# A change to a kernel

A Trainium2 kernel in raw Bass. Each change is traced through the code before it is run; then its result is given, and at the end why.

## The inputs

From the reference program:

~~~python
D_MODEL = 1024
BATCH = 1
SEQ = 256
DEPTH = 1
N_HEADS = 8
QK_NOPE_DIM = 64
QK_ROPE_DIM = 32
V_HEAD_DIM = 64
Q_LORA_RANK = 256
KV_LORA_RANK = 128
ATTN_WIDTH = N_HEADS * V_HEAD_DIM
CONV_WIDTH = 512
CONV_K = 3
N_BRANCH = 2
BRANCH_WIDTH = 512
D_FF = 2816
N_SUB = 3
ROPE_THETA = 10000.0
Q_BLOCK = 128
EPS = 1e-6
IN_COLS = Q_LORA_RANK + KV_LORA_RANK + QK_ROPE_DIM + 3 * CONV_WIDTH + N_BRANCH * D_MODEL
GRID_W = 64
HEAD_DIM_A = 128
N_Q_HEADS_A = 8
N_KV_HEADS_A = 2
HEAD_DIM_B = 64
N_HEADS_PER_DIL = 4
DIL_PAIRS = ((128, 1), (512, 4), (2048, 16))
N_HEADS_B = N_HEADS_PER_DIL * len(DIL_PAIRS)
BAND_BLOCK = 64
N_REL_BUCKETS = 32
REL_MAX_DIST = 1024
D_FF_2 = 4 * D_MODEL
D_PLE = 256
NORM_EPS = 1e-6
NEG_INF = -1e30
SPLIT_SIZES = (
    N_Q_HEADS_A * HEAD_DIM_A,
    N_KV_HEADS_A * HEAD_DIM_A,
    N_KV_HEADS_A * HEAD_DIM_A,
    N_HEADS_B * HEAD_DIM_B,
    N_HEADS_B * HEAD_DIM_B,
    N_HEADS_B * HEAD_DIM_B,
    D_MODEL,
    D_MODEL,
)
def setup_inputs(seed=0):
    out = dict(first_inputs(seed))
    for name, value in second_inputs(seed + 1).items():
        if name != "x":
            out[name + "_2"] = value
    return out
def setup_inputs(seed=0):
    import zlib
    import numpy as np
    out = dict(_drawn_inputs(seed))
    spreads = {}
    factors = {'b_ada': 2.871,
     'q_a_norm': 8.0,
     'kv_a_norm': 8.0,
     'q_norm_nope': 8.0,
     'k_norm_nope': 8.0,
     'q_norm_rope': 8.0,
     'k_norm_rope': 8.0,
     'norm_mix_g_2': 7.644,
     'b_gate_2': 21.684,
     'q_norm_g_2': 8.0,
     'k_norm_g_2': 8.0,
     'norm_ple_g_2': 200.0,
     'norm_mlp_g_2': 5.835,
     'p_2': 3.428,
     'w_ple_gate_2': 4.888,
     'w_ple_2': 3.437}
    for name, (base, spread) in spreads.items():
        noise = np.random.default_rng([zlib.crc32(name.encode()), seed]).standard_normal(out[name].shape)
        drawn = base * np.exp(spread * noise) if base else spread * noise
        out[name] = __import__('jax').numpy.asarray(drawn.astype(out[name].dtype))
    for name, factor in factors.items():
        out[name] = (out[name] * factor).astype(out[name].dtype)
    return out
~~~

## The kernel

This version passes the check below. Parts that the changes do not touch are left out, as marked.

~~~python
from contextlib import ExitStack
import concourse.bass as bass
from concourse import mybir
F32 = mybir.dt.float32
F32R = mybir.dt.float32r
I32 = mybir.dt.int32
ALU = mybir.AluOpType
ACT = mybir.ActivationFunctionType
AX = mybir.AxisListType
P = 128
S = 256
T = S // P
D = 1024
KD = D // P
N = 512
EPS = 1e-6
UNIT = 4 * N
SLOTS = 3
D_FF = 2816
FG = 256
GROUPS = D_FF // FG
D_FF_2 = 4096
GROUPS_2 = D_FF_2 // N
# ... lines 24 to 31 left out
HB, DB, NG = 4, 64, 3
A_SCALE = float(DA) ** -0.5
B_SCALE = float(DB) ** -0.5
ZB = NG * HB * DB
# ... lines 36 to 38 left out
RUN = 2 * P
# ... lines 40 to 43 left out
PAIRS = KD
ADA_FIRST = 2 * KD
# ... lines 46 to 51 stand in the diff
PIECES = (0, 3, 1, 2)
U_FFN = (0, 59)
# ... lines 54 to 56 left out
U_WOB, U_WOA, U_WO2, U_FF, U_PLE, U_PGATE = 114, 115, 119, 123, 153, 156
# ... lines 58 to 84 left out
def build(nc, A, out):
    ctx = ExitStack()
    with ctx:
        def sb(name, shape, dt=F32):
            return ctx.enter_context(nc.sbuf_tensor(name, shape, dt))
        signals = {}
        def sig(name):
            if name not in signals:
                signals[name] = ctx.enter_context(nc.semaphore(name))
            return signals[name]
        raw = sb("raw", [P, SLOTS, UNIT])
        whi = sb("whi", [P, SLOTS, UNIT], F32R)
        wlo = sb("wlo", [P, SLOTS, UNIT], F32R)
        ada = sb("ada", [P, 3, D])
        x = sb("x", [P, T, D])
        hT = sb("hT", [P, 2, KD, S], F32R)
# ... lines 101 to 132 left out
        silu = shaped(sp.take(T * N), "p (t n) -> p t n", t=T)
        hid = shaped(sp.take(T * N), "p (t n) -> p t n", t=T)
# ... lines 135 to 143 left out
        YP = ctx.enter_context(nc.psum_tensor("YP", [P, 4 * N], F32))
        GP = ctx.enter_context(nc.psum_tensor("GP", [P, 2 * N], F32))
        TP = ctx.enter_context(nc.psum_tensor("TP", [P, 2 * N], F32))
        def bank(ps, n):
            return ps[:, n * N:(n + 1) * N]
        def pair(ps, n=0):
            return ps[:, n * N:(n + 2) * N].rearrange("p (t n) -> p t n", t=2)
# ... lines 151 to 177 left out
        def group_out(i):
            return pair(TP) if isinstance(i, int) and i == 0 else pair(GP)
# ... lines 180 to 182 left out
        w_hi, w_lo, w_used = sig("unit_hi"), sig("unit_lo"), sig("unit_used")
# ... lines 184 to 195 left out
        hT_hi, hT_lo = hT[:, 0], hT[:, 1]
        def two(n0, k):
            hi = bT[:, n0:n0 + k * S].rearrange("p (k s) -> p k s", k=k)
            lo = bT[:, n0 + k * S:n0 + 2 * k * S].rearrange("p (k s) -> p k s", k=k)
            return hi, lo
        hidT = two(0, 4)
# ... lines 202 to 265 left out
        turn = shaped(sp.take(2 * T * 16), "p (u t r) -> p u t r", u=2, t=T)
# ... lines 267 to 367 left out
        def _(pe):
            def passes(out_ap, xT, k, t, slot, at, width, start, stop):
                return passes_of(out_ap, xT, k, t, whi[:, slot, at:at + width], wlo[:, slot, at:at + width], start, stop)
            def passes_of(out_ap, xT, k, t, hi, lo, start, stop):
                tok = slice(t * P, (t + 1) * P)
# ... lines 373 to 378 stand in the diff
                        pe.wait_ge(w_lo, u + k // 4 + 1)
                    if each is not None:
                        pe.wait_ge(sig(each[0]), each[1] + k + 1)
                    for t in range(T):
                        last = passes(outs[t][:, 0:width], xT, k, t, (u + k // 4) % SLOTS, (k % 4) * N, width,
# ... lines 384 to 386 left out
            def rows_unit(v, slot, xT, k0, nk, start, stop, js=(0, 1)):
                pe.wait_ge(w_lo, v + 1)
                for j in js:
                    for t in range(T):
                        for n in range(2):
                            last = passes(bank(YP, 2 * t + n), xT, k0 + j, t, slot, (2 * j + n) * N, N,
                                          start and j == 0, stop and j == 1)
                if 1 in js:
                    last.then_inc(w_used, 1)
# ... lines 396 to 420 left out
            def project_first(phase, u, outs, insert, width=N, ahead=False):
                for t in range(T):
                    if phase == 1:
                        pe.wait_ge(sig("bvec_set"), t + 1)
                    for k in range(KD):
# ... lines 426 to 445 left out
                        if t == T - 1 and k % 4 == 3:
                            last.then_inc(sig("first_up") if ahead and k == KD - 1 else w_used, 1)
# ... lines 448 to 461 left out
            def project_tiles(u, xT, nk, outs, phase=None, at=None):
                for t in range(T):
                    for k in range(nk):
                        if t == 0 and k % 4 == 0:
                            pe.wait_ge(w_lo, u + k // 4 + 1)
                        if t == T - 1 and k == at:
                            turn_tile(phase, 0)
                        last = passes(outs[t], xT, k, t, (u + k // 4) % SLOTS, k % 4 * N, N, k == 0, k == nk - 1)
# ... lines 470 to 477 left out
                last.then_inc(sig("bvec"), 1)
            def swiglu(f, u0):
# ... lines 480 to 511 stand in the diff
                    if k:
                        pe.wait_ge(sig("piece_lo"), FIRST - 1 + k)
                    pe.wait_ge(sig("h0"), k + 1)
                    for i, g in enumerate(PIECES if k == 0 else range(FIRST)):
                        if k == 0 and i < FIRST - 1:
                            pe.wait_ge(sig("piece_lo"), i + 1)
                        elif k == 0:
                            pe.wait_ge(w_lo, 1)
                        elif i == 2:
# ... lines 521 to 523 left out
                        if k == KD - 1 and g == FIRST - 1:
# ... lines 525 to 528 left out
                        if k == KD - 1 and g < FIRST - 1:
                            last.then_inc(sig("first_up"), 1)
                    last.then_inc(w_used, 1)
                def first_turns(i):
                    pe.wait_ge(hid_ready, i + 1)
# ... lines 534 to 538 left out
                def first_rows(i):
                    pe.wait_ge(hidT_ready, i + 1)
                    rows_unit(KD + i, (KD + i) % SLOTS, first_hidT(i), 0, 2, i == 0, False)
                if f == 0:
                    for k in range(KD):
                        first_up(k)
                    first_turns(1)
                    pe.wait_ge(hid_ready, 3)
                    first_rows(0)
                    first_turns(2)
                    first_rows(1)
# ... lines 550 to 568 stand in the diff
                return [bank(ps, 0), bank(ps, 1)]
            Y01, Y23, G01, T01 = ([bank(YP, 0), bank(YP, 1)], [bank(YP, 2), bank(YP, 3)],
                                  halves(GP), halves(TP))
            x_hl = (hT_hi, hT_lo)
            pe.wait_ge(sig("c_loaded"), 16)
            pe.wait_ge(sig("ones_set"), 1)
            for n in range(2):
                last = nc.tensor.matmul(bank(GP, n), ones[0:1, :], c_row[:, n * N:(n + 1) * N], start=True, stop=True)
# ... lines 577 to 653 left out
            def some_chunks(a, b, waits):
                for m in range(a, b):
# ... lines 656 to 662 left out
                    for t in range(T):
                        for at, name, value in waits:
# ... lines 665 to 780 left out
            def class_passes(out_ap, k, t, slot, at, width):
                x_hi, x_lo = [classes(v[:, k, :])[:, t, :] for v in x_hl]
                hi, lo = whi[:, slot, at:at + width], wlo[:, slot, at:at + width]
# ... lines 784 to 830 left out
            def turn_z(r):
# ... lines 832 to 837 left out
                src, at = (zq, 2 * r * P) if r < 4 else (zkv, 0) if r == 4 else (zb, 2 * (r - 5) * P)
# ... lines 839 to 893 left out
            def values_b(s):
# ... lines 895 to 900 left out
                for j, (g, k) in enumerate(((0, 0), (0, 1), (1, t), (2, t))):
                    at = 2 * ZB + (g * HB + h) * DB
# ... lines 903 to 974 left out
            for k in range(KD):
# ... lines 976 to 980 left out
                for t in range(T):
                    last = passes(bank(GP, t), mT2, k, t, (U_WO2 + k // 4) % SLOTS, k % 4 * N, N, k == 0, k == KD - 1)
                if k % 4 == 3:
                    last.then_inc(w_used, 1)
            project_tiles(U_WO2 + 2, mT2, KD, T01, 4, 4)
            hid_ready, hidT_ready, past = sig("hid"), sig("hidT"), 2 * GROUPS
# ... lines 987 to 1005 stand in the diff
            def ff_turn():
                pe.wait_ge(hid_ready, past + 2)
                for k in range(4):
                    for t in range(T):
                        last = nc.tensor.transpose(TP[:, k * S + t * P:k * S + (t + 1) * P],
                                                   hid[:, t, k * P:(k + 1) * P], ident[:, :])
                last.then_inc(sig("hid_turned"), 1)
            def ff_down(c, half, v, slot):
                pe.wait_ge(hidT_ready, c * 2 + (past + half + 1))
                rows_unit(v, slot, hidT, 2 * half, 2, isinstance(c, int) and (c, half) == (0, 0), False)
            project_first(4, U_FF, [bank(TP, 0), bank(TP, 1)], (0, 4))
            ff_up(1, 0, U_FF + 2, (U_FF + 2) % SLOTS, True)
            ff_down(0, 0, U_FF + 3, (U_FF + 3) % SLOTS)
            ff_down(0, 1, U_FF + 4, (U_FF + 4) % SLOTS)
            ff_up(1, 1, U_FF + 5, (U_FF + 5) % SLOTS)
            with pe.Fori(0, 2) as m:
                for r in range(3):
                    v = U_FF + 6 + 4 * r
                    for half in range(2):
                        ff_down(m * 3 + (1 + r), half, m * 12 + (v + half), (v + half) % SLOTS)
                    for half in range(2):
# ... lines 1027 to 1033 stand in the diff
                for k in range(2):
                    last = passes(bank(GP, t), pT, k, t, U_PLE % SLOTS, (2 * k + n) * N, N, k == 0, k == 1)
                if (t, n) == by_half[-1]:
# ... lines 1037 to 1039 left out
            ff_down(GROUPS_2 - 1, 0, U_PLE + 1, (U_PLE + 1) % SLOTS)
            pe.wait_ge(hidT_ready, past + 2 * GROUPS_2)
            pe.wait_ge(sig("ple_copied"), 4)
            last_rows([U_PLE + 2], hidT, 5, 2)
# ... lines 1044 to 1055 left out
        def _(act):
            def hi(q, slot):
# ... lines 1058 to 1061 left out
                nc.scalar.activation(whi[:, slot, :], raw[:, slot, :], ACT.Copy).then_inc(w_hi, 1)
# ... lines 1063 to 1093 left out
            def scaled_hi(name, ready, base, ps, dst, n, gain, first=0):
                for k in range(first, n):
                    act.wait_ge(sig(ready), base + k // 2 + 1)
# ... lines 1097 to 1107 left out
            def copy(dst, src, name):
                nc.scalar.activation(dst, src, ACT.Copy).then_inc(sig(name), 1)
            def bias_copy(g, ps):
                act.wait_ge(sig("bvec"), g + 1)
                n = min(SPAN, RUNS * RUN - g * SPAN)
                copy(bvec[0:HB, g * SPAN:g * SPAN + n], ps[0:HB, 0:n], "bvec_set")
# ... lines 1114 to 1118 left out
            def first_h(k):
# ... lines 1120 to 1122 left out
                                     scale=modA[:, k:k + 1]).then_inc(sig("hy_ready0"), 1)
                act.wait_ge(sig("hy_ready0"), k + 1)
# ... lines 1125 to 1143 stand in the diff
                    if i < FIRST - 1:
                        act.wait_ge(sig("first_up"), i + 1)
                    else:
                        act.wait_ge(w_used, KD)
                    if i >= 2:
                        act.wait_ge(sig("hid"), i - 1)
                    nc.scalar.activation(first_silu[i], first_banks[i][:, :, 0:FG], ACT.Silu).then_inc(sig("silu"), 1)
                def first_hi(i):
                    act.wait_ge(sig("hid_turned"), i + 1)
                    nc.scalar.activation(first_hidT(i)[0], first_turn(i).rearrange("p (k s) -> p k s", k=2),
                                         ACT.Copy).then_inc(sig("hidT_hi"), 1)
                if f == 0:
# ... lines 1156 to 1161 left out
                    first_silu_of(FIRST - 1)
# ... lines 1163 to 1168 left out
                    act.wait_ge(sig("angles"), 1)
                    nc.scalar.activation(ang[:, :, :, :], ang[:, :, :, :], ACT.Sin).then_inc(sig("sines"), 1)
# ... lines 1171 to 1186 stand in the diff
                with act.Fori(6, 8) as i:
                    group(i)
                spread_gate(2 * f)
                with act.Fori(8, GROUPS - 1) as i:
# ... lines 1191 to 1198 stand in the diff
                    hi(*c)
            act.dma_start(c_row, A["c"]).then_inc(sig("c_loaded"), 16)
# ... lines 1201 to 1203 left out
            nc.scalar.activation(nm[:, 0:1], ones[:, 0:1], ACT.Silu)
# ... lines 1205 to 1208 left out
            nc.scalar.activation(c_act[:, :], GP[:, :], ACT.Silu).then_inc(sig("c_act"), 1)
# ... lines 1210 to 1216 left out
            def first_hi_piece(i):
                c = slice(PIECES[i] * N, (PIECES[i] + 1) * N)
                nc.scalar.activation(whi[:, 0, c], raw[:, 0, c], ACT.Copy)\
                    .then_inc(sig("piece_hi") if i < FIRST - 1 else w_hi, 1)
# ... lines 1221 to 1302 left out
            for t in range(T):
# ... lines 1304 to 1309 left out
                nc.scalar.activation(Kn[:, t, :, 0:NOPE], bank(GP, t).rearrange("p (h d) -> p h d", h=H),
                                     ACT.Copy).then_inc(sig("k_in"), 1)
            nc.scalar.activation(Qn[:, :, :, NOPE:QK], TP[:, 0:2 * 256].rearrange("p (t h d) -> p t h d", t=T, h=H),
                                 ACT.Copy).then_inc(sig("q_in"), 1)
# ... lines 1314 to 1325 left out
            nc.scalar.activation(gates[:, :, 0:N], pair(YP, 2), ACT.Sigmoid).then_inc(sig("gate_set"), 1)
# ... lines 1327 to 1337 left out
            nc.scalar.activation(gates[:, :, N:2 * N], pair(GP), ACT.Sigmoid).then_inc(sig("gate_set"), 1)
# ... lines 1339 to 1408 left out
            nc.scalar.activation(ahead_hi, ahead_raw, ACT.Copy).then_inc(sig("v_in"), 1)
# ... lines 1410 to 1536 left out
            his(122, U_FF + 1)
            gained(4, 0, "mlp")
            his(U_FF + 1, U_FF + 2)
            gained(4, 1, "mlp")
            his(U_FF + 2, U_FF + 3)
# ... lines 1542 to 1544 left out
            square(4, 0, 1)
            def unit_at(v, m=0):
                hi(m * 4 + v // SLOTS, v % SLOTS)
# ... lines 1548 to 1554 stand in the diff
                     "hidT_hi")
# ... lines 1556 to 1564 stand in the diff
            square(4, 1, 1)
            ff_cross(1, 0, U_FF + 3)
            unit_at(U_FF + 5)
            act.wait_ge(w_used, U_FF + 4)
            ff_hi(1, 0)
            unit_at(U_FF + 6)
            unit_at(U_FF + 7)
            act.wait_ge(sig("last_loaded"), 32)
            copy(pT[0][:, :, :], pT32[:, :, :], "pT_hi")
            with act.Fori(0, 2) as m:
                for r in range(3):
                    v = U_FF + 6 + 4 * r
# ... lines 1577 to 1635 left out
        def _(dve):
# ... lines 1637 to 1646 left out
            def lo(q, slot):
# ... lines 1648 to 1715 left out
            def modulate(phase, sub):
                b0 = COLS["b_ada"][0] + 24 * sub
                link(nc.vector.tensor_tensor(mod[:, 24 * sub:24 * sub + 16], mod[:, 24 * sub:24 * sub + 16],
                                             cols[:, b0:b0 + 16], ALU.add))
                link(nc.vector.scalar_tensor_tensor(modA[:, :], mod[:, 24 * sub + 8:24 * sub + 16], 1.0,
                                                    col("norm_w", KD * sub, KD), ALU.add, ALU.mult))
                nc.vector.tensor_scalar(modA[:, :], modA[:, :], 1.0 / RS_SCALE, None, ALU.mult)\
                    .then_inc(sig("mod_ready"), 1)
            def split(phase, t, ks):
                for k in ks:
# ... lines 1726 to 1732 left out
                    else:
                        dve.wait_ge(sig(f"hy_ready{t}"), ready(phase, t, k))
                        link(nc.vector.tensor_copy(hT_hi[:, k, tok(t)], hy[:, k, tok(t)]))
                        nc.vector.tensor_tensor(hT_lo[:, k, tok(t)], hy[:, k, tok(t)], hT_hi[:, k, tok(t)].bitcast(F32),
                                                ALU.subtract).then_inc(sig(f"h{t}"), 1)
# ... lines 1738 to 1743 left out
            def scaled_lo(name, ready, base, ps, dst, n, gain, first=0):
                for k in range(first, n):
                    dve.wait_ge(sig(ready), base + k - k % 2 + 2)
# ... lines 1747 to 1824 left out
            def axial_tables():
                dve.wait_ge(sig("table_loaded"), 48)
                cosx, sinx = tabs_a[:, 0], tabs_a[:, 1]
                for w, name in ((1, "ka"), (0, "qa")):
# ... lines 1829 to 1833 left out
                            nc.vector.tensor_tensor(tabs_a[:, 2 * w + 1, t, a], g[:, o:o + 32], sinx[:, t, a], ALU.mult)
                        ins = nc.vector.tensor_tensor(tabs_a[:, 2 * w, t, :], g[:, :], cosx[:, t, :], ALU.mult)
# ... lines 1836 to 1850 stand in the diff
                    return [(i + (base + 2 + j) // SLOTS, (base + 2 + j) % SLOTS) for j in range(3)]
                per = RING4 if f == 0 else RING
                ada0 = ADA_FIRST + RING4 * (1 - FIRST) if f == 0 else ADA - 3 * RING
                def ada_of(i, j):
                    if f == 0:
                        ada_block(j, i - (FIRST - 1), mod4[:, j:j + 1])
                    else:
                        ada_block(j, i + (ada0 - ADA_RING3) // RING + (ADA_RING3 - ADA_FIRST) // RING4, mod4[:, j:j + 1])
                def ada_keep(i, skip=0):
                    dve.wait_ge(ada_done, i * per + (ada0 + per))
                    at = i * per + ada0
                    nc.vector.tensor_copy(mod[:, at + skip:at + per] if isinstance(i, int) else mod[:, bass.ds(at, per)],
                                          mod4[:, skip:per]).then_inc(sig("mod_kept"), 1)
# ... lines 1864 to 1878 stand in the diff
                        ada_keep(i)
                def first_hidden(i):
                    dve.wait_ge(sig("silu"), i + 1)
                    nc.vector.tensor_tensor(first_hid[i], first_silu[i], first_banks[i][:, :, FG:2 * FG], ALU.mult)\
                        .then_inc(sig("hid"), 1)
                def first_hidden_lo(i):
                    dve.wait_ge(sig("hidT_hi"), i + 1)
                    hi_, lo_ = first_hidT(i)
                    nc.vector.tensor_tensor(lo_, first_turn(i).rearrange("p (k s) -> p k s", k=2),
                                            hi_.bitcast(F32), ALU.subtract).then_inc(sig("hidT"), 1)
                if f == 0:
# ... lines 1890 to 1903 left out
                    for j in range(RING4):
                        ada_of(FIRST - 1, j)
                    ada_keep(FIRST - 1)
                    rope_tables()
                    with dve.Fori(FIRST, FIRST + 1) as i:
                        group(i, True)
                    gate_columns(0, 0.5)
                    with dve.Fori(FIRST + 1, GROUPS - 1) as i:
# ... lines 1912 to 1921 stand in the diff
                        group(i, True)
                    gate_columns(2, 0.5)
                    axial_tables()
                    with dve.Fori(3, GROUPS - 1) as i:
# ... lines 1926 to 1937 stand in the diff
            def ada_some(a, b):
                for n in range(a, b):
# ... lines 1940 to 1943 left out
            def gtbank(t, n):
                return bank((GP, TP)[n], t)
# ... lines 1946 to 1955 left out
            def first_lo_piece(i):
# ... lines 1957 to 1959 left out
                else:
                    dve.wait_ge(w_hi, 1)
                    dve.wait_ge(sig("piece_lo"), FIRST - 1)
                nc.vector.tensor_tensor(wlo[:, 0, c], raw[:, 0, c], whi[:, 0, c].bitcast(F32), ALU.subtract)\
                    .then_inc(sig("piece_lo") if i < FIRST - 1 else w_lo, 1)
# ... lines 1965 to 1969 left out
            def first_lo_half(k, half):
                slot, c = k % SLOTS, slice(half * 2 * N, (half + 1) * 2 * N)
                if half:
                    dve.wait_ge(w_hi, k + 1)
                    dve.wait_ge(sig("piece_lo"), FIRST - 1 + k)
                else:
                    dve.wait_ge(sig("piece_hi"), FIRST - 1 + k)
                nc.vector.tensor_tensor(wlo[:, slot, c], raw[:, slot, c], whi[:, slot, c].bitcast(F32), ALU.subtract)\
                    .then_inc(w_lo if half else sig("piece_lo"), 1)
            ada_pair(1)
            for k in range(1, KD):
                first_lo_half(k, 0)
                first_lo(k)
                first_lo_half(k, 1)
# ... lines 1984 to 1990 stand in the diff
                    dve.wait_ge(sig("piece_hi"), HEAD_PIECES + j + 1)
                else:
                    dve.wait_ge(w_hi, U_C0 + 2)
                nc.vector.tensor_tensor(wlo[:, slot, c], raw[:, slot, c], whi[:, slot, c].bitcast(F32), ALU.subtract)\
# ... lines 1995 to 2062 left out
            nc.vector.tensor_tensor(xv[:, :, :], xv[:, :, :], pair(GP), ALU.mult).then_inc(sig("u_set"), 1)
# ... lines 2064 to 2147 left out
            for h in range(H):
# ... lines 2149 to 2163 left out
                if h == 6:
                    los(54, 55)
                    dve.wait_ge(sig("oT_hi"), 1)
                    nc.vector.tensor_tensor(oT[1][:, 0:2, :], bank(TP, 0).rearrange("p (k s) -> p k s", k=2),
                                            oT[0][:, 0:2, :].bitcast(F32), ALU.subtract).then_inc(sig("oT"), 2)
# ... lines 2169 to 2194 left out
            nc.vector.tensor_tensor(ahead_lo, ahead_raw, ahead_hi.bitcast(F32), ALU.subtract).then_inc(sig("u_set"), 1)
# ... lines 2196 to 2373 left out
            los(121, U_FF + 1)
# ... lines 2375 to 2378 left out
            los(U_FF + 1, U_FF + 2)
            gained_lo(4, 1, "mlp", range(KD))
            los(U_FF + 2, U_FF + 3)
            norm_factor(4, 0)
# ... lines 2383 to 2392 stand in the diff
                dve.wait_ge(sig("hidT_hi"), c * 2 + (2 * GROUPS + half + 1))
                nc.vector.tensor_tensor(hidT[1][:, 2 * half:2 * half + 2, :],
                                        hid[:, half, :].rearrange("p (k s) -> p k s", k=2),
# ... lines 2396 to 2402 stand in the diff
                dve.wait_ge(sig("hidT_hi"), 2 * GROUPS + half + 1)
                nc.vector.tensor_tensor(hidT[1][:, 2 * half:2 * half + 2, :],
                                        bank(TP, half).rearrange("p (k s) -> p k s", k=2),
                                        hidT[0][:, 2 * half:2 * half + 2, :].bitcast(F32), ALU.subtract)\
                    .then_inc(sig("hidT"), 1)
            unit_at(U_FF + 4)
            ff_sum(1, 0)
# ... lines 2410 to 2412 left out
            unit_at(U_FF + 5)
            ff_lo(1, 0)
            unit_at(U_FF + 6)
# ... lines 2416 to 2473 left out
def constants():
# ... lines 2475 to 2498 left out
    for b, (g, phase) in enumerate(((0, -1), (0, 0), (0, 1), (1, 0), (2, 0))):
# ... lines 2500 to 2502 left out
        at = b * RUN + np.arange(RUN)
        onehot[BUCKETS, at[seen]] = 0.0
        onehot[bucket(dist)[seen], at[seen]] = 1.0
    return causal, inv, axial, onehot
def stream(w):
    import numpy as np
    out = np.zeros((UNITS + 1, P, UNIT), np.float32)
    def full(u):
        return u + (u >= AHEAD)
    def put(u, blocks):
        per = UNIT // blocks.shape[2]
        for j in range(0, blocks.shape[0], per):
            b = blocks[j:j + per]
            out[u + j // per, :, :b.shape[0] * b.shape[2]] = b.transpose(1, 0, 2).reshape(P, -1)
    def chunk(u, m):
# ... lines 2518 to 2523 stand in the diff
            c = slice(i * FG, (i + 1) * FG)
            u = full(U_FFN[f]) + (0 if i == 0 else 3 * i - 1)
# ... lines 2526 to 2533 stand in the diff
    chunk(full(U_C0), win[:, :C0])
    for u, a in ((full(U_XV), 0), (full(U_GC), 2), (full(U_GB), 1)):
        chunk(u, win[:, C0 + a * CH:C0 + (a + 1) * CH])
    for n in range(4):
        chunk(full(U_GATE) + 2 * n, win[:, C0 + 3 * CH + n * N:C0 + 3 * CH + (n + 1) * N])
    uq = w["w_uq"][0].reshape(2, P, H, QK)
    ukv = w["w_ukv"][0].reshape(P, H, 2 * NOPE)
    out[full(U_UQ)] = np.concatenate([uq[0, :, :, :NOPE].reshape(P, N), uq[1, :, :, :NOPE].reshape(P, N),
                                uq[0, :, :, NOPE:].reshape(P, 256), uq[1, :, :, NOPE:].reshape(P, 256),
                                ukv[:, :, :NOPE].reshape(P, N)], axis=1)
    out[full(U_UKV), :, :N] = ukv[:, :, NOPE:].reshape(P, N)
# ... lines 2545 to 2554 left out
    chunk(full(U_KVA), w2[:, nq:nq + 2 * nkv])
    for n in range(2):
        chunk(full(U_QA) + 2 * n, w2[:, n * N:(n + 1) * N])
    b0 = nq + 2 * nkv
    for n in range(4):
        chunk(full(U_ZB) + 2 * n, w2[:, b0 + n * N:b0 + (n + 1) * N])
        chunk(full(U_GATE2) + 2 * n, w2[:, b0 + 3 * ZB + n * N:b0 + 3 * ZB + (n + 1) * N])
    chunk(full(U_ZBH), w2[:, b0 + 4 * N:b0 + 3 * ZB])
    put(full(U_WOB), w["w_out_b_2"][0].reshape(2, P, D))
    put(full(U_PLE), w["w_ple_2"][0].reshape(2, P, D))
    for c in range(GROUPS_2):
        a = slice(c * N, (c + 1) * N)
        if c == 0:
# ... lines 2568 to 2575 stand in the diff
def kernel(**inputs):
    import numpy as np
# ... lines 2578 to 2581 left out
    def down(v):
        return v.reshape(-1, P).T
# ... lines 2584 to 2619 left out
~~~

## The check

Each version is built for the chip and then run in the instruction-level simulator with its race detector on. The run must end, and the outputs must be finite and agree with the reference within bounds. A version can fail by a data race, a semaphore race, a deadlock, NaN or inf, wrong values, a read of memory that it has not written, or a refusal by the build. The simulator fills memory that was never written with NaN and refuses most reads of bytes that still belong to an earlier tile.

## Change 1, to the kernel above

~~~diff
--- before.py
+++ after.py
@@ -46,6 +46,7 @@
 ADA_RING3 = 6 * KD
 RING4, RING = 4, 3
 FIRST = 4
+INNER = 2 * (2 * GROUPS - FIRST - 1)
 HEAD_PIECES = FIRST - 1 + KD
 WARM_X, WARM = 24, 16
 OUTER = 3
@@ -373,6 +374,18 @@
                 nc.tensor.matmul(out_ap, xT[0][:, k, tok], hi, start=start, stop=False)
                 nc.tensor.matmul(out_ap, xT[0][:, k, tok], lo, start=False, stop=False)
                 return nc.tensor.matmul(out_ap, xT[1][:, k, tok], hi, start=False, stop=stop)
+            def stationary(out_ap, slot, j):
+                both = out_ap.rearrange("p (a s) -> p a s", a=2)
+                for k in range(KD):
+                    at = (j * KD + k) * P
+                    hi, lo = whi[:, slot, at:at + P], wlo[:, slot, at:at + P]
+                    if k < KD - 1:
+                        nc.tensor.matmul(both, hi, hT[:, :, k, :], start=k == 0, stop=False)
+                        nc.tensor.matmul(out_ap[:, 0:S], lo, hT_hi[:, k, :], start=False, stop=False)
+                    else:
+                        nc.tensor.matmul(out_ap[:, 0:S], lo, hT_hi[:, k, :], start=False, stop=False)
+                        last = nc.tensor.matmul(both, hi, hT[:, :, k, :], start=False, stop=True)
+                return last
             def project(u, xT, nk, outs, width=N, each=None):
                 for k in range(nk):
                     if k % 4 == 0:
@@ -480,32 +493,29 @@
                 hid_ready, hidT_ready, turned_h = sig("hid"), sig("hidT"), sig("hid_turned")
                 past = GROUPS * f
                 base = u0 - f
-                def up(v, slot, half):
+                n0 = FIRST - (GROUPS - FIRST + FIRST - 1) * f
+                def up(i, v, slot, half):
                     pe.wait_ge(w_lo, v + 1)
-                    for j in range(4):
-                        k = 4 * half + j
-                        for t in range(T):
-                            last = passes(bank(GP, t), (hT_hi, hT_lo), k, t, slot, j * N, N, k == 0, k == KD - 1)
+                    if not isinstance(i, int) or i > n0:
+                        pe.wait_ge(sig("plus"), i * 2 + (half - 2 * n0 - 1))
+                    else:
+                        pe.wait_ge((hid_ready, hidT_ready)[half], FIRST)
+                    for j in range(2):
+                        last = stationary(bank((GP, TP)[half], j), slot, j)
                     last.then_inc(w_used, 1)
                 def turn(i):
                     pe.wait_ge(hid_ready, i + (past + 1))
                     for k in range(2):
                         for t in range(T):
-                            last = nc.tensor.transpose(TP[:, k * S + t * P:k * S + (t + 1) * P],
+                            last = nc.tensor.transpose(YP[:, k * S + t * P:k * S + (t + 1) * P],
                                                        hid[:, t, k * P:(k + 1) * P], ident[:, :])
                     last.then_inc(turned_h, 1)
-                def group(i, q_of, last=False):
+                def group(i, q_of):
                     (qa, sa), (qb, sb_), (qc, sc) = q_of
-                    up(qa * SLOTS + sa, sa, 0)
-                    up(qb * SLOTS + sb_, sb_, 1)
+                    up(i, qa * SLOTS + sa, sa, 0)
+                    up(i, qb * SLOTS + sb_, sb_, 1)
                     pe.wait_ge(hidT_ready, i + past)
-                    if last:
-                        rows_unit(qc * SLOTS + sc, sc, hidT, 0, 2, False, False, (0,))
-                        turn(i)
-                        rows_unit(qc * SLOTS + sc, sc, hidT, 0, 2, False, False, (1,))
-                    else:
-                        rows_unit(qc * SLOTS + sc, sc, hidT, 0, 2, False, False)
-                        turn(i)
+                    rows_unit(qc * SLOTS + sc, sc, hidT, 0, 2, False, False)
                 def places(i):
                     return [(i + (base - 1 + j) // SLOTS, (base - 1 + j) % SLOTS) for j in range(3)]
                 def first_up(k):
@@ -550,19 +560,19 @@
                     pe.wait_ge(hidT_ready, 3)
                     first_turns(3)
                     first_rows(2)
-                    with pe.Fori(FIRST, GROUPS - 1) as i:
+                    group(FIRST, places(FIRST))
+                    with pe.Fori(FIRST + 1, GROUPS - 1) as i:
                         group(i, places(i))
                 else:
                     project_first(2, u0, [bank(TP, 0), bank(TP, 1)], (0, 7), N, True)
-                    up(base + 2, (base + 2) % SLOTS, 0)
+                    up(1, base + 2, (base + 2) % SLOTS, 0)
                     turn(0)
-                    up(base + 3, (base + 3) % SLOTS, 1)
+                    up(1, base + 3, (base + 3) % SLOTS, 1)
                     pe.wait_ge(hidT_ready, past + 1)
                     rows_unit(base + 4, (base + 4) % SLOTS, hidT, 0, 2, True, False)
-                    turn(1)
                     with pe.Fori(2, GROUPS - 1) as i:
                         group(i, places(i))
-                group(GROUPS - 1, places(GROUPS - 1), True)
+                group(GROUPS - 1, places(GROUPS - 1))
                 pe.wait_ge(hidT_ready, past + GROUPS)
                 last_rows([base + 32], hidT, 3 if f else None, 2)
             def halves(ps):
@@ -987,19 +997,9 @@
             def ff_up(c, half, v, slot, turn=False):
                 pe.wait_ge(w_lo, v + 1)
                 if not isinstance(c, int) or c >= 2:
-                    pe.wait_ge(sig("ff_sum"), c * 2 + (half - 3))
+                    pe.wait_ge(sig("plus"), c * 2 + (half - 3 + INNER))
                 for j in range(2):
-                    out_ = bank((GP, TP)[half], j)
-                    both = out_.rearrange("p (a s) -> p a s", a=2)
-                    for k in range(KD):
-                        at = (j * KD + k) * P
-                        hi, lo = whi[:, slot, at:at + P], wlo[:, slot, at:at + P]
-                        if k < KD - 1:
-                            nc.tensor.matmul(both, hi, hT[:, :, k, :], start=k == 0, stop=False)
-                            nc.tensor.matmul(out_[:, 0:S], lo, hT_hi[:, k, :], start=False, stop=False)
-                        else:
-                            nc.tensor.matmul(out_[:, 0:S], lo, hT_hi[:, k, :], start=False, stop=False)
-                            last = nc.tensor.matmul(both, hi, hT[:, :, k, :], start=False, stop=True)
+                    last = stationary(bank((GP, TP)[half], j), slot, j)
                     if turn and j == 0:
                         ff_turn()
                 last.then_inc(w_used, 1)
@@ -1027,7 +1027,7 @@
                         ff_up(m * 3 + (2 + r), half, m * 12 + (v + 2 + half), (v + 2 + half) % SLOTS)
             pe.wait_ge(sig("pT"), 1)
             pe.wait_ge(w_lo, U_PLE + 1)
-            pe.wait_ge(sig("ff_sum"), 2 * GROUPS_2 - 3)
+            pe.wait_ge(sig("plus"), 2 * GROUPS_2 - 3 + INNER)
             for t, n in by_half:
                 if n:
                     pe.wait_ge(sig("ple_copied"), t + 1)
@@ -1125,19 +1125,20 @@
                 nc.scalar.activation(hT_hi[:, k, :], hy0[:, k, :], ACT.Copy).then_inc(sig("h_hi0"), 1)
             def swiglu(f, u0):
                 base = u0 - f
-                def silu_of(i, v):
-                    if isinstance(i, int) and i == 0:
-                        act.wait_ge(sig("first_up"), FIRST)
-                    else:
-                        act.wait_ge(w_used, v + 1)
-                    if not isinstance(i, int) or i >= 1:
-                        act.wait_ge(sig("hid"), i + GROUPS * f)
-                    nc.scalar.activation(silu[:, :, 0:FG], group_out(i)[:, :, 0:FG], ACT.Silu)\
-                        .then_inc(sig("silu"), 1)
+                n0 = FIRST - (GROUPS - FIRST + FIRST - 1) * f
+                def cross(i, half):
+                    act.wait_ge(w_used, i * 3 + (base + half))
+                    act.wait_ge(sig("hid"), i + GROUPS * f)
+                    copy(silu[:, half, :].rearrange("p (j s) -> p j s", j=2), pair((GP, TP)[half])[:, :, S:2 * S],
+                         "cross")
+                def silu_of(i):
+                    act.wait_ge(sig("plus"), i * 2 + (1 - 2 * n0))
+                    nc.scalar.activation(silu[:, 0, :], silu[:, 0, :], ACT.Silu).then_inc(sig("silu"), 1)
                 def hidden_hi(i, k0=0):
-                    act.wait_ge(sig("hid_turned"), i + (GROUPS * f + 1))
-                    nc.scalar.activation(hidT[0][:, k0:k0 + 2, :], TP[:, 0:2 * S].rearrange("p (k s) -> p k s", k=2),
-                                         ACT.Copy).then_inc(sig("hidT_hi"), 1)
+                    act.wait_ge(sig("hid"), i + (GROUPS * f + 1))
+                    if k0 == 0:
+                        act.wait_ge(w_used, i * 3 + (base + 2))
+                    copy(hidT[0][:, k0:k0 + 2, :], hid[:, 0, :].rearrange("p (k s) -> p k s", k=2), "hidT_hi")
                 def places(i):
                     return [(i + (base + 2 + j) // SLOTS, (base + 2 + j) % SLOTS) for j in range(3)]
                 def first_silu_of(i):
@@ -1171,16 +1172,20 @@
                     his(13, 14)
                 else:
                     his(base + 3, base + 4)
-                    silu_of(0, base + 1)
+                    act.wait_ge(w_used, base + 2)
+                    nc.scalar.activation(silu[:, :, 0:FG], pair(TP)[:, :, 0:FG], ACT.Silu).then_inc(sig("silu"), 1)
                     his(base + 4, base + 5)
-                    hidden_hi(0)
+                    act.wait_ge(sig("hid_turned"), FIRST + 1)
+                    copy(hidT[0][:, 0:2, :], bank(YP, 0).rearrange("p (k s) -> p k s", k=2), "hidT_hi")
                 def group(i):
                     a, b, c = places(i)
+                    cross(i, 0)
                     hi(*a)
-                    silu_of(i, i * 3 + base)
+                    silu_of(i)
+                    cross(i, 1)
                     hi(*b)
+                    hidden_hi(i)
                     hi(*c)
-                    hidden_hi(i)
                 with act.Fori(1 if f else FIRST, 6) as i:
                     group(i)
                 store_gate(2 * f)
@@ -1191,8 +1196,10 @@
                     group(i)
                 i = GROUPS - 1
                 a, b, c = places(i)
+                cross(i, 0)
                 hi(*a)
-                silu_of(i, i * 3 + base)
+                silu_of(i)
+                cross(i, 1)
                 hi(*b)
                 hidden_hi(i, 2)
                 if f:
@@ -1548,7 +1555,7 @@
             def ff_cross(c, half, used):
                 act.wait_ge(w_used, used)
                 copy(silu[:, half, :].rearrange("p (j s) -> p j s", j=2),
-                     pair((GP, TP)[half])[:, :, S:2 * S], "relu")
+                     pair((GP, TP)[half])[:, :, S:2 * S], "cross")
             def ff_hi(c, half):
                 act.wait_ge(sig("hid"), c * 2 + (2 * GROUPS + half + 1))
                 copy(hidT[0][:, 2 * half:2 * half + 2, :], hid[:, half, :].rearrange("p (k s) -> p k s", k=2),
@@ -1556,9 +1563,9 @@
             unit_at(U_FF + 3)
             act.wait_ge(w_used, U_FF + 2)
             for t in range(T):
-                nc.scalar.activation(silu[:, t, :], bank(TP, t), ACT.Relu).then_inc(sig("relu"), 1)
+                nc.scalar.activation(silu[:, t, :], bank(TP, t), ACT.Relu).then_inc(sig("cross"), 1)
             unit_at(U_FF + 4)
-            act.wait_ge(sig("hid_turned"), 2 * GROUPS + 1)
+            act.wait_ge(sig("hid_turned"), FIRST + 2)
             for half in range(2):
                 copy(hidT[0][:, 2 * half:2 * half + 2, :], bank(TP, half).rearrange("p (k s) -> p k s", k=2), "hidT_hi")
             square(4, 1, 0)
@@ -1836,15 +1843,19 @@
                     link(ins)
             def swiglu(f, u0):
                 base = u0 - f
+                n0 = FIRST - (GROUPS - FIRST + FIRST - 1) * f
+                def plus(i, half):
+                    dve.wait_ge(sig("cross"), i * 2 + (half + 1 - 2 * n0))
+                    a = silu[:, half, :].rearrange("p (j s) -> p j s", j=2)
+                    nc.vector.tensor_tensor(a, pair((GP, TP)[half])[:, :, 0:S], a, ALU.add).then_inc(sig("plus"), 1)
                 def hidden(i):
                     dve.wait_ge(sig("silu"), i + (GROUPS * f + 1))
-                    if not isinstance(i, int) or i >= 1:
-                        dve.wait_ge(sig("hid_turned"), i + GROUPS * f)
-                    nc.vector.tensor_tensor(hid[:, :, 0:FG], silu[:, :, 0:FG], group_out(i)[:, :, FG:2 * FG], ALU.mult)\
+                    dve.wait_ge(sig("plus"), i * 2 + (2 - 2 * n0))
+                    nc.vector.tensor_tensor(hid[:, 0, :], silu[:, 0, :], silu[:, 1, :], ALU.mult)\
                         .then_inc(sig("hid"), 1)
                 def hidden_lo(i, k0=0):
                     dve.wait_ge(sig("hidT_hi"), i + (GROUPS * f + 1))
-                    nc.vector.tensor_tensor(hidT[1][:, k0:k0 + 2, :], TP[:, 0:2 * S].rearrange("p (k s) -> p k s", k=2),
+                    nc.vector.tensor_tensor(hidT[1][:, k0:k0 + 2, :], hid[:, 0, :].rearrange("p (k s) -> p k s", k=2),
                                             hidT[0][:, k0:k0 + 2, :].bitcast(F32), ALU.subtract)\
                         .then_inc(sig("hidT"), 1)
                 def places(i):
@@ -1864,15 +1875,17 @@
                     dve.wait_ge(sig("mod_kept"), i + (GROUPS - FIRST) * f + (1 if f else 2 - FIRST))
                 def group(i, with_ada):
                     a, b, c = places(i)
+                    plus(i, 0)
                     lo(*a)
                     if with_ada:
                         ada_of(i, 0)
+                    plus(i, 1)
                     hidden(i)
                     lo(*b)
                     if with_ada:
                         ada_of(i, 1)
+                    hidden_lo(i)
                     lo(*c)
-                    hidden_lo(i)
                     if with_ada:
                         for j in range(2, per):
                             ada_of(i, j)
@@ -1912,10 +1925,14 @@
                         group(i, True)
                 else:
                     los(base + 3, base + 4)
-                    hidden(0)
+                    dve.wait_ge(sig("silu"), GROUPS + 1)
+                    nc.vector.tensor_tensor(hid[:, :, 0:FG], silu[:, :, 0:FG], pair(TP)[:, :, FG:2 * FG], ALU.mult)\
+                        .then_inc(sig("hid"), 1)
                     los(base + 4, base + 5)
                     ada_of(0, 1)
-                    hidden_lo(0)
+                    dve.wait_ge(sig("hidT_hi"), GROUPS + 1)
+                    nc.vector.tensor_tensor(hidT[1][:, 0:2, :], bank(YP, 0).rearrange("p (k s) -> p k s", k=2),
+                                            hidT[0][:, 0:2, :].bitcast(F32), ALU.subtract).then_inc(sig("hidT"), 1)
                     ada_of(0, 2)
                     ada_keep(0, 1)
                     with dve.Fori(1, 3) as i:
@@ -1926,12 +1943,15 @@
                         group(i, False)
                 i = GROUPS - 1
                 a, b, c = places(i)
+                plus(i, 0)
                 lo(*a)
                 if f == 0:
                     ada_last(0, 2)
+                    modulate(1, 1)
+                plus(i, 1)
                 hidden(i)
+                hidden_lo(i, 2)
                 lo(*b)
-                hidden_lo(i, 2)
             def ada_last(a, b):
                 for j in range(a, b):
                     ada_block(j, GROUPS - FIRST, mod[:, ADA_RING3 - RING4 + j:ADA_RING3 - RING4 + j + 1])
@@ -1984,7 +2004,6 @@
                 if k + 1 < KD:
                     ada_pair(k + 1)
             swiglu(0, U_FFN[0])
-            modulate(1, 1)
             def c0_lo(j):
                 slot, c = (U_C0 + 1) % SLOTS, slice(j * N, j * N + C0)
                 if j < 3:
@@ -2383,10 +2402,10 @@
             def unit_at(v, m=0):
                 lo(m * 4 + v // SLOTS, v % SLOTS)
             def ff_sum(c, half):
-                dve.wait_ge(sig("relu"), c * 2 + (half + 1))
+                dve.wait_ge(sig("cross"), c * 2 + (half + 1 + INNER))
                 a = silu[:, half, :].rearrange("p (j s) -> p j s", j=2)
-                nc.vector.tensor_tensor(a, pair((GP, TP)[half])[:, :, 0:S], a, ALU.add).then_inc(sig("ff_sum"), 1)
-                dve.wait_ge(sig("ff_sum"), c * 2 + (half - 1))
+                nc.vector.tensor_tensor(a, pair((GP, TP)[half])[:, :, 0:S], a, ALU.add).then_inc(sig("plus"), 1)
+                dve.wait_ge(sig("plus"), c * 2 + (half - 1 + INNER))
                 nc.vector.scalar_tensor_tensor(hid[:, half, :], silu[:, half, :], 0.0, silu[:, half, :],
                                                ALU.max, ALU.mult).then_inc(sig("hid"), 1)
             def ff_lo(c, half):
@@ -2396,7 +2415,7 @@
                                         hidT[0][:, 2 * half:2 * half + 2, :].bitcast(F32), ALU.subtract)\
                     .then_inc(sig("hidT"), 1)
             for t in range(T):
-                dve.wait_ge(sig("relu"), t + 1)
+                dve.wait_ge(sig("cross"), t + 1 + INNER)
                 nc.vector.tensor_tensor(hid[:, t, :], silu[:, t, :], silu[:, t, :], ALU.mult).then_inc(sig("hid"), 1)
             unit_at(U_FF + 3)
             for half in range(2):
@@ -2518,6 +2537,8 @@
         if m.shape[1] < N and m.shape[1] != 256:
             m = np.concatenate([m, np.zeros((m.shape[0], N - m.shape[1]), m.dtype)], axis=1)
         put(u, m.reshape(-1, P, m.shape[1]))
+    def rows_of(m):
+        return m.reshape(KD, P, 2, P).transpose(1, 2, 0, 3).reshape(P, UNIT)
     for f in range(2):
         w13, w2 = w["ffn_w13"][0, f], w["ffn_w2"][0, f]
         for i in range(GROUPS):
@@ -2526,8 +2547,11 @@
             both = np.concatenate([w13[:, :D_FF][:, c], w13[:, D_FF:][:, c]], axis=1)
             if f == 0 and i < FIRST:
                 out[0:KD, :, i * N:(i + 1) * N] = both.reshape(KD, P, N)
+            elif i == 0:
+                chunk(u, both)
             else:
-                chunk(u, both)
+                for half in range(2):
+                    out[u + half] = rows_of(both[:, half * FG:(half + 1) * FG])
             at = KD + i if f == 0 and i < FIRST - 1 else 3 * i + 4 if i < GROUPS - 1 else 32
             put(full(U_FFN[f]) + at, w2[c].reshape(2, P, D))
     win = w["w_in"][0]
@@ -2568,8 +2592,7 @@
             chunk(full(U_FF), w["w_ff1_2"][0][:, a])
         else:
             for half, u in enumerate((2, 5) if c == 1 else (4 * c, 4 * c + 1)):
-                blocks = w["w_ff1_2"][0][:, a].reshape(KD, P, 4, P)[:, :, 2 * half:2 * half + 2]
-                out[full(U_FF) + u] = blocks.transpose(1, 2, 0, 3).reshape(P, UNIT)
+                out[full(U_FF) + u] = rows_of(w["w_ff1_2"][0][:, a][:, half * FG:(half + 1) * FG])
         at = 3 if c == 0 else 4 * c + 2 if c < GROUPS_2 - 1 else 31
         put(full(U_FF) + at, w["w_ff2_2"][0][a].reshape(4, P, D))
     return np.delete(out, AHEAD, 0), out[AHEAD]
~~~

### Trace

1. Hunks in order.
   - Constants: `INNER = 2 * (2 * GROUPS - FIRST - 1)`.
   - PE: `stationary` is factored out of `ff_up`. `up` writes GP (half 0) or TP (half 1) with new waits on `plus`, `hid` and `hidT`. `turn` moves from TP to YP bank 0, and `group` loses its turn. In f=1, `turn(1)` goes.
   - PE, last FFN: `ff_sum` is renamed `plus` with offset INNER.
   - ACT: `cross`, new `silu_of` and `hidden_hi`; the f=1 group 0 lines are written out; group order changes; `relu` becomes `cross`; the `hid_turned` target becomes FIRST + 2.
   - DVE: `plus`, new `hidden` and `hidden_lo`, group order, f=1 group 0 written out, `modulate(1, 1)` moved, offsets in `ff_sum`.
   - Host: `rows_of`, with two half units for every later group.

2. Constants. GROUPS is 11 and FIRST is 4, so INNER = 2*(22-5) = 34. For f=0, `n0` = 4; for f=1, `n0` = 4 - 10 = -6. The f=0 groups 4..10 give 14 increments of `cross` and of `plus`; the f=1 groups 1..10 give 20 more. The total of 34 equals INNER.

3. Do the count targets follow?
   - `plus(4,0)` waits cross >= 8+1-8 = 1 and `plus(10,1)` waits 20+2-8 = 14.
   - f=1: `plus(1,0)` waits 2+1+12 = 15, the middle `plus(5,0)` waits 23, and `plus(10,1)` waits 34.
   - `silu_of(1)` waits 2+1+12 = 15, its own half 0. `hidden(1)` waits plus 16 and silu 13.
   - The last FFN starts with cross >= 35 and 36 for its two ReLU tiles.

   The numbering closes.

4. Host layout. `rows_of` turns [1024, 256] into [P, j, k, 128], flat offset (j*8+k)*128, which is `at = (j * KD + k) * P` in `stationary`. Size is 2*8*128 = 2048 = UNIT. Group 4 of f=0 goes to stream unit 11; PE `places(4)` gives 12+0-1 = 11. Gate columns are half 0 and up columns half 1; ACT applies Silu to `silu[:, 0, :]` and DVE multiplies by half 1. Correct.

5. `stationary` output. `both` covers 2*256 = 512 fp32, one bank. Its first matmul has start True at k=0 over the whole bank; the lo-weight matmul adds to the first 256 columns. `cross` copies columns S:2S from both banks, and `plus` adds columns 0:S. The sum is hi·hi + lo·hi + hi·lo. The operands are legal: one PSUM input on DVE, and ACT writes SBUF.

6. Is GP or TP overwritten before it is read? `up(5,0)` waits plus >= 10-8-1 = 1, so `plus(4,0)` has read GP, and that DVE instruction waited on `cross(4,0)`. `up(5,1)` waits 2, TP read. `up(10,1)` waits 20+1-8-1 = 12, which is `plus(9,1)`. At i=4 the else branch waits `hid` >= 4, then `hidT` >= 4, after the last first-group reads of the products and turned copies. Closed as far as the printed lines go; the definition of `first_banks` is left out.

7. Buffers in a steady group. `hidden(i+1)` rewrites `hid[:, 0, :]`; DVE ran `hidden_lo(i)` first, which waited `hidT_hi`, so ACT's read is done. `hidden_hi(4)` waits w_used >= 12+0+2 = 14, the count after PE's rows unit 13, so hidT is free. `cross(5,0)` waits `hid` >= 5, so group 4's silu reads are done. PE issues both `up` calls of group i before waiting hidT for i-1, and neither depends on that wait, so no cycle appears.

8. f=1 start, PE side: u0 = 59, base = 58. Before `project_first`, ring units 0..58 are used, so w_used = 59. The call is `project_first(2, u0, [bank(TP, 0), bank(TP, 1)], (0, 7), N, True)`, with `ahead` True. Its increment is:
   `if t == T - 1 and k % 4 == 3: last.then_inc(sig("first_up") if ahead and k == KD - 1 else w_used, 1)`.
   So t=1, k=3 gives w_used = 60, and t=1, k=7 gives `first_up` its fourth increment, after three from f=0. Then `up(1, base + 2, ...)` uses unit 60 and makes w_used 61.

9. Does that numbering agree with the other waits? `cross(1, 0)` waits 3+58+0 = 61, which is `up(1,0)`. `cross(1,1)` waits 62, unit 61. `rows_unit(base + 4)` is unit 62, count 63; group 2's first unit is 6+58-1 = 63, count 64 = `i * 3 + base`. The ring count is thus index plus one throughout, and 60 belongs to unit 59 alone, k=0..3.

10. f=1 start, ACT side. The removed line was, for i == 0, `act.wait_ge(sig("first_up"), FIRST)`. The new lines are `act.wait_ge(w_used, base + 2)` and then Silu over `pair(TP)[:, :, 0:FG]`. The target is 60. Is the accumulation in TP bank 1 complete at 60? By step 8, count 60 comes from t=1, k=3. The passes for k=4..7 of t=1, four k steps of three matmuls, still write `bank(TP, 1)`. The only increment attached to them is `first_up`.

11. Does another wait close it? The preceding `his(base + 3, base + 4)` converts unit 61 into slot 1, last held by unit 58, so slot reuse needs only w_used 59. Waits of ACT's earlier hT work concern inputs to these matmuls, not their results. DVE's group 0 line waits only `silu` >= 12 and reads `pair(TP)[:, :, FG:2 * FG]`, so it inherits the same gap. Nothing printed now waits for the fourth `first_up` before these reads. The Trainium skill page on PSUM states that a TensorE write and a ScalarE access on one bank and quadrant at once is a collision, and that the hardware does not arbitrate.

12. Remaining places. `turn(0)` waits hid >= 12 and writes YP bank 0; rows with start True wait hidT >= 12, so its reads are over. `hid_turned` reaches 4 in f=0, 5 at `turn(0)`, 6 at `ff_turn`, matching FIRST + 1 and FIRST + 2. `hidden(1)` rewriting hid after `turn(0)` is ordered through `cross(1,1)`, which waits `up(1,1)`, issued after the turn; the TensorE page says matmuls complete in program order. `up(1,1)` writing TP follows `turn(0)`'s hid wait.

13. Weighing. Counts, layout and steady-state bank reuse close. The f=1 group 0 Silu is released one accumulation half early: ACT reads TP bank 1 while PE's k=4..7 matmuls into it are unordered. The missing order exists on every schedule, and partial sums would be a consequence. The forecast is a data race on TP, with a bank conflict, at the start of the second FFN.

Verdict before the run: it fails with a data race (chance of passing: 4 in 100).

### Result

The version failed with a data race.

~~~text
PsumBankConflict: PSUM bank conflict (core 0): Activation READ(TP) and the earlier PE WRITE(TP) both use PSUM bank 7, partitions 0-31, and nothing orders them: the earlier instruction is PE instruction #1811 and engine Activation is only synchronized with PE instructions through #1805.
Prior Instruction I-1981 :  PE Matmult out=[dt.float32@TP_set+512:[[1024, 128], [1, 512]]] in=[dt.float32r@bT_set+512:[[4096, 128], [1, 512]], dt.float32r@hT_set+3456:[[4096, 128], [1, 128]]] start_tensor_calc=False stop_tensor_calc=False tile_size=(128, 128) tile_position=(0, 0) 
Current Instruction I-5154 : ACT Activation wait:S[unit_used]>=60 out=[dt.float32@arena_set+4096:[[19968, 128], [512, 2], [1, 256]]] in=[dt.float32@TP_set:[[1024, 128], [512, 2], [1, 256]], 0, 1, 0] func=ActivationFunctionType.Silu  update:S[silu]++1
~~~

## Trying a fix

Step 10 found this. `unit_used` >= 60 covers PE through #1805, t=1, k=3. Instruction #1811 is the low pass of k=5 into `bank(TP, 1)`. The Silu needs the fourth `first_up`, attached to k=7; DVE then inherits completion through `silu`.

~~~diff
--- before.py
+++ after.py
@@ -1173,5 +1173,5 @@
                 else:
                     his(base + 3, base + 4)
-                    act.wait_ge(w_used, base + 2)
+                    act.wait_ge(sig("first_up"), FIRST)
                     nc.scalar.activation(silu[:, :, 0:FG], pair(TP)[:, :, 0:FG], ACT.Silu).then_inc(sig("silu"), 1)
                     his(base + 4, base + 5)
~~~

The fourth `first_up` comes from the last matmul of `project_first`, so both TP banks are complete before ACT reads them, and DVE follows through `silu`. PE needs nothing from this Silu before that increment, so no cycle appears. Three increments come from f=0 and one from here, so the target is reachable. The remaining risk is a later fault in the left-out lines around the moved `modulate(1, 1)` or the renamed counts. Chance of passing: 87 in 100.

The patched version passed the check.

The run confirms the one changed wait in the simulator; the patched version was not run on a chip. The patch cures the fault. It puts back only the wait that `silu_of` had for i = 0 and keeps the new layout, the `plus` and `cross` counts and the turn in YP. The overlap of Silu with the k = 4..7 matmuls, given up here, was the fault itself. The printed lines show no other place to mend.

## Why change 1 failed

A reader that needs a finished accumulation has to be ordered after its last matmul; an increment of that matmul or of a later one on PE can do this, while an earlier increment orders only the matmuls up to it. Before the change, `silu_of` waited on the last matmul's own increment for i = 0. The Trainium skill's PSUM page adds that such a collision is not arbitrated, raises an error and mostly gives the reader wrong data. A chip could meet that collision here, and the Silu could also read partial sums (not run).

The trace in hindsight. Steps 8 and 10 decided it, and both hold: the count 60 comes from k = 3, and only `first_up` marks k = 7. Recounted, the targets 15, 16, 23, 34, 61, 62 and 64 hold.

Step 6 rested on the left-out definition of `first_banks`. Steps 8, 11 and 12 also leaned on left-out lines: part of `project_first`, the body of `his`, and the increments that bring `hid_turned` to 4. The patched version settles these doubts for the simulator, since it keeps the layout, the `plus` and `cross` counts, the `hid_turned` targets and the moved `turn`. The trace named no second fault beyond the DVE read inheriting the same gap, which the patch closes through `silu`.

To carry over. When a helper with a special case for its first trip is written out inline, check that the wait proves the last matmul of the accumulation complete, for instance by an increment from it or from one that PE issues after it. Here the `ahead` flag sent that final increment to another semaphore than the per-unit count.
